# A change to a kernel

A Trainium2 kernel in raw Bass. Each change is traced through the code before it is run; then its result is given, and at the end why.

## The inputs

From the reference program:

~~~python
D_MODEL = 1024
BATCH = 1
SEQ = 1024
DEPTH = 1
DEC_BATCH = 8
DEC_SEQ = 4
PAST_LEN = 8192
PAGE_SIZE = 128
D_MIX = D_MODEL
D_CONV = D_MIX // 2
D_LRU = D_MIX - D_CONV
CONV_GROUPS = 8
LRU_HEADS = 8
LRU_HEAD_DIM = D_LRU // LRU_HEADS
CONV_WIDTH = 31
LRU_CONV_WIDTH = 4
LRU_C = 8.0
D_FF = 2816
D_PLE = 256
D_IN = 2 * D_CONV + 2 * D_LRU
EPS = 1e-6
FFN_RES_WEIGHT = 0.5
kernel_name = "hymba_conformer_rglru_macaron_step"
~~~

The reference program's inputs, by name, type and shape:

~~~text
x_prompt: float32 [1, 1024, 1024]
x_sample: float32 [8, 4, 1024]
cache_conv: float32 [1, 8, 30, 512]
state_lru_conv: float32 [1, 8, 3, 512]
state_lru_h: float32 [1, 8, 512]
p_prompt: float32 [1, 1, 1024, 256]
p_sample: float32 [1, 8, 4, 256]
ffn1_pre_g: float32 [1, 1024]
ffn1_post_g: float32 [1, 1024]
ffn1_w_gu: float32 [1, 1024, 5632]
ffn1_w_down: float32 [1, 2816, 1024]
mix_pre_g: float32 [1, 1024]
mix_post_g: float32 [1, 1024]
w_in: float32 [1, 1024, 2048]
conv_w: float32 [1, 31, 512]
conv_b: float32 [1, 512]
conv_norm_g: float32 [1, 512]
lru_conv_w: float32 [1, 4, 512]
lru_conv_b: float32 [1, 512]
lru_wa: float32 [1, 8, 64, 64]
lru_ba: float32 [1, 512]
lru_wx: float32 [1, 8, 64, 64]
lru_bx: float32 [1, 512]
lru_lambda: float32 [1, 512]
w_out: float32 [1, 1024, 1024]
ffn2_pre_g: float32 [1, 1024]
ffn2_post_g: float32 [1, 1024]
ffn2_w_gu: float32 [1, 1024, 5632]
ffn2_w_down: float32 [1, 2816, 1024]
ple_norm_g: float32 [1, 1024]
ple_w_gate: float32 [1, 1024, 1024]
ple_w_proj: float32 [1, 256, 1024]
ple_post_g: float32 [1, 1024]
~~~

## The kernel

This version passes the check below. Parts that the changes do not touch are left out, as marked.

~~~python
from contextlib import ExitStack
import concourse.bass as bass
from concourse import mybir
F32 = mybir.dt.float32
F32R = mybir.dt.float32r
ALU = mybir.AluOpType
ACT = mybir.ActivationFunctionType
P = 128
D = 1024
KT = D // P
FF = 2816
NJ = 4
PLE = 256
PT = PLE // P
SEQ, NB, DEC = 1024, 8, 4
TOK = SEQ + NB * DEC
NC = 3
C = TOK // NC
LAST = SEQ - 2 * C
CW, LW = 31, 4
CH, LH = CW - 1, LW - 1
TP = 15
EPS = 1e-6
G = 2
NI = FF // P // G
# ... lines 26 to 31 stand in the diff
           ("ffn2_pre_g", 8), ("ffn2_post_g", 8), ("ple_norm_g", 8), ("ple_post_g", 8),
           ("conv_b", 4), ("conv_norm_g", 4), ("lru_conv_b", 4), ("lru_ba", 4), ("lru_bx", 4),
           ("lru_lambda", 4), ("lru_conv_w", 16)]
ROW = {}
for _name, _n in VECTORS:
    ROW[_name] = sum(n for _, n in VECTORS[:len(ROW)])
NROWS = sum(n for _, n in VECTORS)
def ring_plan():
    at, n = {}, 0
# ... lines 41 to 50 left out
    at["ffn", 0] = n - 4 * NC
    assert n == at["ffn", 0] + 4 * NC
    n = at["ffn", 0] + NI * STEP
# ... lines 54 to 80 left out
    for c in range(NC):
        for q in range(4):
            for t in range(4):
# ... lines 84 to 87 left out
                put("ple", c, q, t)
            if (c, q) in ((2, 1), (2, 3)):
                for s in range(6):
                    put("yT", int(q == 3), s)
    for s in range(6):
        put("yT", 2, s)
    return at, n
NORMS = ([("pre1", c, KT) for c in range(NC)]
         + [(n, c, KT) for c in range(NC) for n in ("post1", "pre2")]
         + [("conv", c, NJ) for c in range(NC)]
         + [(n, c, KT) for c in range(NC) for n in ("post2", "pre3")]
         + [(n, c, KT) for c in range(NC) for n in ("post3", "pre4")]
         + [("post4", c, KT) for c in range(NC)])
NORM = {(n, c): i for i, (n, c, _) in enumerate(NORMS)}
TILES = [t for _, _, t in NORMS]
BEHIND = [i for i, (n, _, _) in enumerate(NORMS) if not n.startswith("pre")]
SQ0 = [sum(TILES[:i]) for i in range(len(TILES) + 1)]
ADD0 = [sum(t - 1 for t in TILES[:i]) for i in range(len(TILES) + 1)]
def aux_plan():
    at, n = {}, 0
# ... lines 108 to 121 left out
RING, RING_N = ring_plan()
AUX = aux_plan()
WIDE0 = {"ffn1": 0, "mix": 2 * NI, "ffn2": 2 * NI + 8 + 4 * NC, "ple": 4 * NI + 8 + 4 * NC}
N_WIDE = WIDE0["ple"] + 4 * NC
def gate_at(f, i, c):
    if isinstance(i, int) and i == NI - 1:
# ... lines 128 to 137 stand in the diff
def build(nc, a, out):
    ctx = ExitStack()
    with ctx:
        base = (nc.sbuf_base + 63) // 64 * 64
        at = [base]
        def place(name, shape, dt=F32, offset=None):
            size = 4
            for s in shape[1:]:
                size *= s
            if offset is None:
                offset = at[0]
                at[0] += (size + 31) // 32 * 32
            t = nc.alloc_sbuf_tensor_at(name, [P] + list(shape[1:]), dt, offset=offset)
            return t, offset, offset + (size + 31) // 32 * 32
        def tile(name, shape, dt=F32):
            return place(name, shape, dt)[0]
        x_hi = tile("x_hi", [P, KT, TOK], F32R)
        x_lo = tile("x_lo", [P, KT, TOK], F32R)
        w_hi = [tile(f"w_hi{s}", [P, KT * WIDE], F32R) for s in range(2)]
        w_lo = [tile(f"w_lo{s}", [P, KT * WIDE], F32R) for s in range(2)]
        raw = tile("raw", [P, KT * WIDE])
        rstd_pre = tile("rstd_pre", [P, TOK])
# ... lines 160 to 166 stand in the diff
        half_g = tile("half_g", [P, 2 * KT])
        eps_t = tile("eps_t", [P, 1])
        sp = tile("sp", [P, 8, NJ])
        st_out = tile("st_out", [P, NJ, 36])
# ... lines 171 to 174 left out
        wd_hi, wd_at, _ = place("wd_hi", [P, G * D], F32R)
        wd_lo = tile("wd_lo", [P, G * D], F32R)
        tmp_g, tmp_at, _ = place("tmp_g", [P, 2, C])
# ... lines 178 to 180 left out
        rawd, rawd_at, _ = place("rawd", [P, G * D])
        ffn_end = at[0]
        x_in = place("x_in", [P, 3 * NC - 1, D], offset=pool0)[0]
        x_in8 = place("x_in8", [P, 1, D], offset=wd_at + 4096)[0]
        rows = place("rows", [P, 3 * P], offset=wd_at)[0]
        st_rows = place("st_rows", [P, NJ * P], offset=wd_at + 4 * 3 * P)[0]
        p_in = place("p_in", [P, 3 * NC, PLE], offset=tmp_at)[0]
        y_stage = place("y_stage", [P, 2, D], offset=rawd_at)[0]
        at[0] = pool0
        y_hi, yh_at, _ = place("y_hi", [P, KT, TOK], F32R)
        y_lo, yl_at, _ = place("y_lo", [P, KT, TOK], F32R)
        gp, g_at, _ = place("gp", [P, NJ, CH + SEQ])
        mix_end = at[0]
        gs, _, e = place("gs", [P, NJ, NB, CH + DEC], offset=norm_at)
        assert e <= sq_at
        assert max(ffn_end, mix_end) <= nc.sbuf_usable_end, (ffn_end, mix_end, nc.sbuf_usable_end)
        row = 4 * TOK
        conv = place("conv", [P, NJ, TOK], offset=yl_at)[0]
        hs = place("hs", [P, NJ, TOK], offset=yl_at + 4 * row)[0]
        cache_in = place("cache_in", [P, 2, NJ * P], offset=yl_at + 4 * row)[0]
        gs_new = place("gs_new", [P, NJ, NB * CH], offset=yl_at + 4 * row)[0]
        gate_raw = place("gate_raw", [P, 2, NJ, P], offset=yl_at + 4 * row + 4096)[0]
        cv_stage = place("cv_stage", [P, 3, NJ * P], offset=yl_at + 6 * row)[0]
        ux_p, _, e = place("ux_p", [P, 2, LH + C], offset=yh_at)
        ux_s, _, e = place("ux_s", [P, 2, NB, LH + DEC], offset=e)
        xc_hi, _, e = place("xc_hi", [P, 2, C], F32R, offset=e)
        xc_lo, _, e = place("xc_lo", [P, 2, C], F32R, offset=e)
        diag, _, e = place("diag", [P, TP, P], offset=e)
        assert e <= yh_at + 4 * row
        gw_hi, _, e = place("gw_hi", [P, 2, NJ, P], F32R, offset=yh_at + 4 * row)
        gw_lo, _, e = place("gw_lo", [P, 2, NJ, P], F32R, offset=e)
# ... lines 212 to 218 left out
        oc, _, e = place("oc", [P, KT, C], offset=g_at)
        st_stage, _, e = place("st_stage", [P, NJ * P], offset=e)
        ge, _, e = place("ge", [P, 2, C], offset=e)
        assert e <= mix_end
        ps = ctx.enter_context(nc.psum_tensor("ps", [P, BANKS, 512], F32))
# ... lines 224 to 232 left out
        def rstd_tile(i):
            name, c, _ = NORMS[i]
# ... lines 235 to 244 left out
        def sem(name):
            return ctx.enter_context(nc.semaphore(name))
# ... lines 247 to 249 left out
        psum_full = sem("psum_full")
        psum_free = sem("psum_free")
# ... lines 252 to 255 left out
        wide_lo = sem("wide_lo")
# ... lines 257 to 264 left out
        add_done = sem("add_done")
# ... lines 266 to 268 left out
        x_lo_done = sem("x_lo_done")
# ... lines 270 to 294 left out
        yb_lo_done = sem("yb_lo_done")
# ... lines 296 to 304 left out
        y_out = [sem(f"y_out{s}") for s in range(2)]
# ... lines 306 to 348 left out
        def _(sp_eng):
            eng = sp_eng
            def load_wide(v, src=None):
                src = wide_src(v) if src is None else src
                for h in range(2):
                    if not isinstance(v, int) or v > 0:
                        eng.wait_ge(wide_lo, v * 2 + (h - 1))
# ... lines 356 to 374 left out
            def store(n):
                c, q = divmod(n, 3)
                w, r0 = min(P, C - P * q), C * c + P * q
                eng.wait_ge(psum_free, RING["yT", c, 2 * q + 1] + 1)
                if n == 8:
                    w = LAST - 2 * P
                    eng.dma_start(out["y_sample"].rearrange("b t n -> (b t) n"),
                                  y_stage[w:w + NB * DEC, n % 2, :]).then_inc(y_out[n % 2], 16)
                eng.dma_start(out["y_prompt"][0, r0:r0 + w, :], y_stage[0:w, n % 2, :]
                              ).then_inc(y_out[n % 2], 16)
# ... lines 385 to 396 left out
            eng.wait_ge(psum_full, RING["ffn", 0] + NI * STEP)
# ... lines 398 to 403 left out
            for g, name in enumerate(("lru_wa", "lru_wx")):
                w = a[name][0].rearrange("(j two) r n -> two r j n", two=2)
                for half in range(2):
                    eng.dma_start(gate_raw[64 * half:64 * half + 64, g, :, 64 * half:64 * half + 64],
                                  w[half]).then_inc(gate_in, 16)
# ... lines 409 to 418 left out
            for dst, r in ((out["lconv_p"][0, 0], 0),
                           (out["lconv_s"][0].rearrange("b w n -> (b w) n"), LH),
                           (out["h_p"][0], LH + NB * LH), (out["h_s"][0], LH + NB * LH + 1)):
                eng.dma_start(dst, st_stage[r:r + dst.shape[0], :]).then_inc(states_out, 16)
            for v in range(WIDE0["mix"] + 9, WIDE0["ffn2"] + 2):
                load_wide(v)
            eng.wait_ge(yb_lo_done, 12)
            eng.wait_ge(states_out, 64)
            eng.wait_ge(x_lo_done, 3 * PAIRS + PAIRS)
# ... lines 428 to 444 left out
            for s in range(2):
                eng.wait_ge(y_out[s], (96, 64)[s])
# ... lines 447 to 449 left out
        def _(eng):
# ... lines 451 to 458 left out
        def _(eng):
            def bank(n, ncols=C):
                if n >= BANKS:
                    eng.wait_ge(psum_free, n - BANKS + 1)
                return ps[:, n % BANKS, 0:ncols]
            def bank_at(base_n, off):
                eng.wait_ge(psum_free, base_n + (off - BANKS + 1))
# ... lines 466 to 472 left out
            def tile_product(dst, s, t, c):
# ... lines 474 to 477 left out
                mm.then_inc(psum_full, 1)
            def start_products(n0, specs, c):
                dsts = [bank(n0 + i) for i in range(len(specs))]
                for k in range(KT):
                    eng.wait_ge(psum_free, RING["xT", c, k] + 1)
                    for dst, (s, t) in zip(dsts, specs):
                        wh, wl = wide(s, k, t)
                        mm = passes(dst, wh, wl, x_hi[:, k, cols(c)], x_lo[:, k, cols(c)],
                                    k == 0, k == KT - 1)
                        if k == KT - 1:
                            mm.then_inc(psum_full, 1)
            def norm_sum(name, c):
                i = NORM[name, c]
                n = AUX["norm", i]
                eng.wait_ge(add_done, ADD0[i + 1])
                if n >= 2:
                    eng.wait_ge(aux_free, n - 1)
                for q in range(3):
                    t0 = min(P * q, C - P)
                    mm = eng.matmul(ps_aux[:, n % 2, q:q + 1], ssum[:, i % 2, t0:t0 + P],
                                    ones[:, 0:1], start=True, stop=True)
                mm.then_inc(aux_full, 1)
            def norm_spread(name, c):
                i = NORM[name, c]
                n = AUX["spread", i]
                eng.wait_ge(inv_done, i + 1)
                eng.wait_ge(aux_free, n - 1)
                for q in range(3):
                    w = min(P, C - P * q)
                    mm = eng.matmul(ps_aux[:, n % 2, P * q:P * q + w],
                                    std[:, 4 + q:5 + q].broadcast_to([P, P]), ident[:, P - w:P],
                                    start=True, stop=True)
                mm.then_inc(aux_full, 1)
            def down_products(f, i, c):
                Q, off = NI * NC * G * f, down_at(f, i, c)
                eng.wait_ge(a_lo_done, i * (NC * G) + (Q + 2 * c + 2))
                for m in range(KT):
                    bank_at(i * STEP, off + m)
                    dst = ps[:, (off + m) % BANKS, 0:C]
                    for t in range(G):
                        sl = slice(t * D + m * P, t * D + m * P + P)
                        mm = passes(dst, wd_hi[:, sl], wd_lo[:, sl], a_hi[:, t, cols(c)],
                                    a_lo[:, t, cols(c)], t == 0, t == G - 1)
                    mm.then_inc(psum_full, 1)
# ... lines 522 to 548 stand in the diff
                            if t == 1:
                                norm_sum(post, 0)
                            if t == 2:
                                norm_spread(post, 0)
                        if c == 2:
                            if t == 1:
                                norm_sum(pre, 0)
                            if t == 2:
                                norm_spread(pre, 0)
                                norm_sum(post, 1)
                            if t == 3:
                                norm_spread(post, 1)
                    gate_products(f, i, c, hook)
                    if c == 0:
                        down_ready(f, i)
                    down_products(f, i, c)
            def norms_behind(post, pre):
                def hook(n):
                    if n == 1:
                        norm_sum(pre, 1)
                    if n == 2:
                        norm_spread(pre, 1)
                        norm_sum(post, 2)
                    if n == 3:
                        norm_spread(post, 2)
                return hook
            def to_features(src, n, c, k):
                dst = bank(n)
                for q in range(3):
                    w = min(P, C - P * q)
                    mm = eng.transpose(dst[:, P * q:P * q + w],
                                       src(3 * c + q)[0:w, k * P:k * P + P], ident[0:w, 0:w])
                mm.then_inc(psum_full, 1)
            eng.wait_ge(const_ready, 4)
            for c in range(NC):
# ... lines 584 to 586 left out
                if c == 0:
                    eng.wait_ge(rows_in, 16 * (len(VECTORS) + 3))
                    dst = bank(RING["params"], 512)
                    eng.transpose(dst[:, 0:NROWS], rows[0:NROWS, 0:P], ident[0:NROWS, 0:NROWS])
# ... lines 591 to 595 left out
                    mm.then_inc(psum_full, 1)
                    eng.wait_ge(wide_lo, 2)
                start_products(gate_at(0, 0, c), SPECS[:2], c)
                norm_sum("pre1", c)
                if c == 0:
                    eng.wait_ge(wide_lo, 4)
# ... lines 602 to 610 left out
            eng.wait_ge(wide_lo, 2 * (WIDE0["mix"] + 1))
            behind = norms_behind("post1", "pre2")
            for c in range(NC):
                eng.wait_ge(x_lo_done, PAIRS * (c + 1))
                for n in range(4):
                    if (c, n) == (0, 2):
                        eng.wait_ge(wide_lo, 2 * (WIDE0["mix"] + 2))
# ... lines 618 to 624 left out
            for s in range(2):
                dst = bank(RING["cache", s], 4 * 4 * CH)
# ... lines 627 to 630 left out
                mm.then_inc(psum_full, 1)
# ... lines 632 to 640 left out
            def in_unit(u, behind=None):
                eng.wait_ge(wide_lo, 2 * (WIDE0["mix"] + u + 1))
# ... lines 643 to 647 left out
            def conv_group(j, c):
                dst = bank(RING["conv", j, c])
# ... lines 650 to 662 left out
                mm.then_inc(psum_full, 1)
            def conv_states():
                eng.wait_ge(gs_new_done, 1)
                for s in range(3):
                    n = RING["convout", s]
                    eng.wait_ge(psum_free, n - BANKS + 1)
                    for j in range(NJ):
# ... lines 670 to 672 left out
                        mm = eng.transpose(ps[0:w, n % BANKS, j * P:j * P + P], src, ident[:, :])
                    mm.then_inc(psum_full, 1)
            in_unit(2)
            in_unit(3)
            for x in range(NJ * NC):
                j, c, t = lru_tile(x)
                u = 4 + x // 6
                if x % 6 == 0:
                    eng.wait_ge(wide_lo, 2 * (WIDE0["mix"] + u + 1))
# ... lines 682 to 687 left out
            def gelu_hook(n):
                if n % 4 == 3:
                    norm_sum("conv", n // 4)
                if n % 4 == 0 and n:
                    norm_spread("conv", n // 4 - 1)
# ... lines 693 to 695 left out
            eng.wait_ge(psum_free, n - BANKS + 1)
            for j in range(NJ):
                mm = eng.transpose(ps[0:36, n % BANKS, j * P:j * P + P], st_out[:, j, :], ident[:, :])
            mm.then_inc(psum_full, 1)
            in_unit(7, lambda n: gelu_hook(n + 6))
            def out_unit(c, q):
                v = WIDE0["mix"] + 8 + 4 * c + q
# ... lines 703 to 709 stand in the diff
                        wh, wl = wide(v % 2, k, t)
                        mm = passes(dst, wh, wl, y_hi[:, k, cols(c)], y_lo[:, k, cols(c)],
                                    k == 0, k == KT - 1)
                    mm.then_inc(psum_full, 1)
                    out_norms(c, 2 * q + t)
            def out_norms(c, n):
                if c == 0:
                    if n == 0:
                        norm_spread("conv", 2)
                    return
                if c > 1 and n == 1:
                    norm_sum("pre3", c - 2)
                if n == 2:
                    if c > 1:
                        norm_spread("pre3", c - 2)
                    norm_sum("post2", c - 1)
                if n == 3:
                    norm_spread("post2", c - 1)
            for c in range(NC):
                for q in range(4):
                    out_unit(c, q)
            def hook(c, n):
                if c == 0:
                    out_norms(3, n)
                if (c, n) == (2, 1):
# ... lines 735 to 741 stand in the diff
            def p_to_features():
                eng.wait_ge(p_read, 16 * 10)
                for c in range(NC):
                    for k in range(PT):
                        to_features(lambda i: p_in[:, i, :], RING["pT", c, k], c, k)
            behind = norms_behind("post3", "pre4")
            def ple_unit(c, q):
                v = WIDE0["ple"] + 4 * c + q
                eng.wait_ge(wide_lo, 2 * (v + 1))
                if q == 0:
                    eng.wait_ge(x_lo_done, 6 * PAIRS + PAIRS * (c + 1))
                for t in range(2):
                    tile_product(bank(RING["ple", c, q, t]), v % 2, t, c)
# ... lines 755 to 762 stand in the diff
                for t in range(2):
                    dst = bank(RING["ple", c, q, 2 + t])
                    for k in range(PT):
                        sl = slice(k * D + (2 * q + t) * P, k * D + (2 * q + t) * P + P)
                        mm = passes(dst, wd_hi[:, sl], wd_lo[:, sl], a_hi[:, k, cols(c)],
                                    a_lo[:, k, cols(c)], k == 0, k == PT - 1)
                    mm.then_inc(psum_full, 1)
            def to_tokens(c):
                for q in range(3):
                    w = min(P, C - P * q)
                    for half in range(2):
                        n = RING["yT", c, 2 * q + half]
                        eng.wait_ge(psum_free, n - BANKS + 1)
                        for k in range(4):
                            kk = 4 * half + k
                            eng.wait_ge(y_fin, PAIRS * c + kk // 2 + 1)
                            mm = eng.transpose(ps[0:w, n % BANKS, k * P:k * P + P],
                                               acc[:, kk, C * c + P * q:C * c + P * q + w],
                                               ident[:, :])
                        mm.then_inc(psum_full, 1)
# ... lines 783 to 786 left out
            norm_sum("pre4", 2)
            ple_unit(1, 2)
            norm_spread("pre4", 2)
            norm_sum("post4", 0)
            ple_unit(1, 3)
            norm_spread("post4", 0)
            ple_unit(2, 0)
            ple_unit(2, 1)
            norm_sum("post4", 1)
            to_tokens(0)
            ple_unit(2, 2)
            norm_spread("post4", 1)
            ple_unit(2, 3)
            norm_sum("post4", 2)
            norm_spread("post4", 2)
# ... lines 802 to 804 left out
        def _(eng):
# ... lines 806 to 810 left out
            def split_half(v, h, s=None, gain=None, last_use=None):
                if s is None:
                    s, gain = v % 2, wide_gain(v)
                if last_use is None and v >= 2:
                    last_use = wide_last_use(v - 2)
                if last_use is not None and h == 0:
                    eng.wait_ge(psum_full, last_use)
                eng.wait_ge(raw_in[h], v * 16 + 16)
                if gain is None:
# ... lines 820 to 829 left out
            def split_down(d, last_use=None):
                if last_use is not None:
                    eng.wait_ge(psum_full, last_use)
                eng.wait_ge(rawd_in, d * 16 + 16)
                eng.activation(wd_hi[:, :], rawd[:, :], ACT.Copy).then_inc(down_hi, 1)
            def square(i, m, src, src_sem=None, count=None):
                if src_sem is not None:
                    eng.wait_ge(src_sem, count)
                if m == 0:
                    if i > 1:
# ... lines 840 to 848 stand in the diff
                n = AUX["norm", i]
                eng.wait_ge(aux_full, n + 1)
                if i > 0:
# ... lines 852 to 863 left out
            def apply_pair(name, c, x0, src, q):
                i = NORM[name, c]
                eng.wait_ge(x_new, x0 + PAIRS * c + q + 1)
# ... lines 867 to 870 left out
            def silu(f, i, c, h):
                R, Q = RING["ffn", f], NI * NC * G * f
                q, n = NC * G * i + (Q + 2 * c + h), STEP * i + (gate_at(f, i, c) + h)
                eng.wait_ge(psum_free, n + 1)
                if f or not isinstance(i, int) or i or c:
                    eng.wait_ge(prod_done, q - 1)
                eng.activation(tmp_s[:, h, :], tmp_g[:, h, :], ACT.Silu).then_inc(silu_done, 1)
            def hidden_hi(f, i, c, h):
                R, Q = RING["ffn", f], NI * NC * G * f
                eng.wait_ge(prod_done, NC * G * i + (Q + 2 * c + h + 1))
                if not isinstance(i, int) or i:
                    eng.wait_ge(psum_full, STEP * i + (R - STEP + 4 * NC + KT * (c + 1)))
                eng.activation(a_hi[:, h, cols(c)], tmp_a[:, h, :], ACT.Copy).then_inc(a_hi_done, 1)
            def hidden_chunk(f, i, c, next_half, hook=None):
                hook = hook or (lambda at: None)
                silu(f, i, c, 0)
                hook("g0")
                silu(f, i, c, 1)
                hook("g1")
                hook("u0")
                last = isinstance(i, int) and i == NI - 1
                if c == 2 and not last:
                    next_half(0, 0)
                hidden_hi(f, i, c, 0)
                if c == 2 and not last:
                    next_half(0, 1)
                hidden_hi(f, i, c, 1)
                if c == 2 and last:
                    next_half(0, 0)
                    next_half(0, 1)
                hook("lo")
# ... lines 902 to 913 left out
            def ffn_step(f, i, hook=None):
                for c in range(NC):
                    hidden_chunk(f, i, c, halves(f, i), hook and (lambda at: hook(c, at)))
                    if c == 0:
                        down_hi_part(f, i)
                for h in range(2):
                    halves(f, i)(1, h)
# ... lines 921 to 923 left out
                    def hook(at):
                        if c == 0 and at == "g0":
                            down_hi_part(f, i)
                        if c == 1 and at == "g1":
                            root(post, 0)
                            spread(post, 0)
                        if c == 2 and at == "u0":
                            root(pre, 0)
                            spread(pre, 0)
                            root(post, 1)
                            spread(post, 1)
# ... lines 935 to 953 left out
            for c in range(NC):
                for k in range(KT):
                    n = RING["xT", c, k]
                    eng.wait_ge(psum_full, n + 1)
# ... lines 958 to 974 left out
            def p_to_features():
                for c in range(NC):
                    for k in range(PT):
                        n = RING["pT", c, k]
                        eng.wait_ge(psum_full, n + 1)
                        eng.activation(a_hi[:, k, cols(c)], ps[:, n % BANKS, 0:C], ACT.Copy
                                       ).then_inc(pt_hi, 1)
# ... lines 982 to 1034 left out
            def diagonals(j):
                for tap in range(TP):
                    if j and tap < TP - 1:
                        eng.wait_ge(diag_free, (TP - 1) * (j - 1) + tap + 1)
                    elif j:
                        eng.wait_ge(psum_full, RING["conv", j - 1, 2] + 1)
# ... lines 1041 to 1096 left out
            def oc_copy(c, m):
                n = RING["wout", c, m]
                eng.wait_ge(psum_full, n + 1)
# ... lines 1100 to 1103 left out
            def behind_out(c, m):
# ... lines 1105 to 1112 left out
                for q in {4: (0,), 5: (1,), 7: (2, 3)}.get(m, ()):
                    apply_pair("pre3", c - 1, 3 * PAIRS, oc_tile, q)
# ... lines 1115 to 1124 left out
            def hook(c, at):
                if (c, at) == (0, "u0"):
                    for m in (1, 2, 3):
                        behind_out(3, m)
                if c < 2 and at == "lo":
                    for q in (2 * c, 2 * c + 1):
                        apply_pair("pre3", 2, 3 * PAIRS, oc_tile, q)
                if (c, at) == (1, "lo"):
                    root("pre3", 2)
                    spread("pre3", 2)
            ffn_step(1, 0, hook)
            with eng.Fori(1, NI - 1) as i:
                ffn_step(1, i)
            ffn_last(1, "post3", "pre4", 6 * PAIRS)
            def gate_unit(c, q, hook=None):
                for t in range(2):
                    eng.wait_ge(psum_free, RING["ple", c, q, t] + 1)
# ... lines 1142 to 1145 left out
                v = WIDE0["ple"] + 4 * c + q + 2
                if v < N_WIDE:
                    split_wide(v)
            def z_squares(c):
                i = NORM["post4", c]
                for m in range(KT):
                    square(i, m, acc[:, m, cols(c)], psum_free,
                           RING["ple", c, m // 2, 2 + m % 2] + 1)
# ... lines 1154 to 1164 stand in the diff
            split_down(2 * NI, RING["ffn", 1] + NI * STEP)
            gate_unit(0, 0, p_to_features)
            root("pre4", 1)
            gate_unit(0, 1, lambda: spread("pre4", 1))
            root("post3", 2)
            spread("post3", 2)
            for q in range(4):
                apply_pair("pre4", 2, 6 * PAIRS, acc_tile, q)
# ... lines 1173 to 1177 left out
            root("post4", 0)
            gate_unit(1, 3)
            spread("post4", 0)
            gate_unit(2, 0)
# ... lines 1182 to 1187 stand in the diff
            z_squares(2)
            root("post4", 2)
            spread("post4", 2)
            stage_out(1)
            stage_out(2)
        @block.vector
        def _(eng):
# ... lines 1195 to 1202 left out
            def bank(n):
                eng.wait_ge(psum_full, n + 1)
                return ps[:, n % BANKS, 0:C]
            def bank_at(reg, n):
                eng.wait_ge(psum_full, reg + (n + 1))
                return ps[:, n % BANKS, 0:C]
            def split_tile(v, k, s=None, gain=None):
                if s is None:
                    s, gain = v % 2, wide_gain(v)
                h = k // 4
                if k % 4 == 0:
                    eng.wait_ge(wide_hi, v * 2 + (h + 1))
                    if gain is None:
                        sl = slice(h * HALF, (h + 1) * HALF)
                        eng.tensor_tensor(w_lo[s][:, sl], raw[:, sl], f32(w_hi[s][:, sl]),
                                          ALU.subtract).then_inc(wide_lo, 1)
                if gain is None:
# ... lines 1220 to 1223 left out
                if k % 4 == 3:
                    ins.then_inc(wide_lo, 1)
# ... lines 1226 to 1231 left out
            def split_down(d):
                eng.wait_ge(down_hi, d + 1)
                eng.tensor_tensor(wd_lo[:, :], rawd[:, :], f32(wd_hi[:, :]), ALU.subtract
                                  ).then_inc(down_lo, 1)
            def add_square(i, m):
# ... lines 1237 to 1243 stand in the diff
                for m in range(1, TILES[i]):
                    add_square(i, m)
            def invert(name, c):
                i = NORM[name, c]
                eng.wait_ge(aux_free, AUX["norm", i] + 1)
                if i:
                    eng.wait_ge(aux_full, AUX["spread", i - 1] + 1)
                eng.reciprocal(std[:, 4:7], std[:, 0:3]).then_inc(inv_done, 1)
# ... lines 1252 to 1255 left out
            def apply_pair(post, c, x0, src, gain, pre, q):
# ... lines 1257 to 1260 left out
                for h in range(2):
                    t = src(c, m + h)[:, 0, :]
                    n = mark(eng.scalar_tensor_tensor(t, t, gain(m + h),
                                                      f32(x_hi[:, m + h, cols(c)]),
                                                      ALU.mult, ALU.add))
                eng.wait_ge(dve_own, n)
                eng.tensor_tensor(two, two, f32(x_lo[:, m:m + 2, cols(c)]), ALU.add
                                  ).then_inc(x_new if pre else y_fin, 1)
                for p in ((q - 1, q) if q == 3 else (q - 1,)):
                    if pre and p >= 0:
                        eng.wait_ge(x_hi_done, x0 + PAIRS * c + p + 1)
                        eng.tensor_tensor(x_lo[:, 2 * p:2 * p + 2, cols(c)], src(c, 2 * p, 2),
                                          f32(x_hi[:, 2 * p:2 * p + 2, cols(c)]), ALU.subtract
                                          ).then_inc(x_lo_done, 1)
# ... lines 1275 to 1277 left out
            def scaled(f, i, c, h, up):
                R, Q = RING["ffn", f], NI * NC * G * f
                q, off = NC * G * i + (Q + 2 * c + h), gate_at(f, i, c) + 2 * up + h
                src = bank_at(i * STEP, off)
                if f or not isinstance(i, int) or i or c:
# ... lines 1283 to 1299 left out
            def hidden_chunk(f, i, c, next_tile, hook=None):
                hook = hook or (lambda at: None)
                if isinstance(i, int) and i == 0:
                    rstd(f"pre{1 + 2 * f}", c)
                scaled(f, i, c, 0, 0)
                hook("g0")
                scaled(f, i, c, 1, 0)
                hook("g1")
                scaled(f, i, c, 0, 1)
                hook("u0")
                last = isinstance(i, int) and i == NI - 1
                if c == 2 and not last:
                    for k in range(4):
                        next_tile(0, k)
                scaled(f, i, c, 1, 1)
                hidden(f, i, c, 0)
                hidden(f, i, c, 1)
                if c == 2 and not last:
                    for k in range(4, 8):
                        next_tile(0, k)
                hidden_lo(f, i, c, 0)
                hidden_lo(f, i, c, 1)
                if c == 2 and last:
                    for k in range(8):
                        next_tile(0, k)
                hook("lo")
            def tiles(f, i):
                def next_tile(s, k):
                    V = WIDE0[f"ffn{f + 1}"]
                    if isinstance(i, int) and i == NI - 1:
                        split_tile(V + 2 * NI + s, k)
                    else:
                        split_tile(i * 2 + (V + 2 + s), k, s, f"ffn{f + 1}_pre_g")
                return next_tile
            def down(f, i, c, m):
                off = down_at(f, i, c) + m
                src = bank_at(i * STEP, off)
                if isinstance(i, int) and i == 0:
                    eng.tensor_copy(acc[:, m, cols(c)], src).then_inc(psum_free, 1)
                    return
                before = down_at(f, None, c) + m - STEP
                eng.wait_ge(psum_free, STEP * i + (before + 1))
                eng.tensor_tensor(acc[:, m, cols(c)], src, acc[:, m, cols(c)], ALU.add
                                  ).then_inc(psum_free, 1)
            def ffn_step(f, i, hook=None):
                for c in range(NC):
                    hidden_chunk(f, i, c, tiles(f, i), hook and (lambda at: hook(c, at)))
                    if c == 0:
                        split_down(i + NI * f)
                down_sums(f, i)
# ... lines 1350 to 1363 left out
                    def hook(at):
                        if c == 0 and at == "g0":
                            split_down(i + NI * f)
                        if c and at == "g1":
                            invert(*((post, 0) if c == 1 else (pre, 0)))
                        if c == 2 and at == "u0":
                            invert(post, 1)
# ... lines 1371 to 1381 left out
            def p_to_features():
                for c in range(NC):
                    for k in range(PT):
                        n = RING["pT", c, k]
                        eng.wait_ge(pt_hi, PT * c + k + 1)
                        eng.tensor_tensor(a_lo[:, k, cols(c)], ps[:, n % BANKS, 0:C],
                                          f32(a_hi[:, k, cols(c)]), ALU.subtract
                                          ).then_inc(psum_free, 1)
            def vectors():
                eng.wait_ge(psum_full, RING["params"] + 1)
# ... lines 1392 to 1466 left out
            def glu_mult(k, c, j):
                eng.wait_ge(sig_done, k + 1)
                w = parts(c)
                dst = gp[:, j, CH + C * c:CH + C * c + w]
                ins = eng.tensor_tensor(dst, dst, glu[:, k % 2, 0:w], ALU.mult)
                if c == 2:
                    dst = gs[:, j, :, CH:CH + DEC]
# ... lines 1474 to 1489 left out
            def hook(t):
                if t == 1:
                    invert("pre2", 1)
                if t == 2:
                    invert("post1", 2)
# ... lines 1495 to 1500 left out
            eng.wait_ge(psum_full, RING["ffn", 0] + NI * STEP)
            eng.memset(gate_raw[:, :, :, :], 0.0).then_inc(gate_zero, 1)
            n_hist = mark(eng.memset(gp[:, :, 0:CH], 0.0))
            for s in range(2):
                n = RING["cache", s]
                eng.wait_ge(psum_full, n + 1)
                for j in range(NJ):
                    ins = eng.tensor_copy(
                        gs[:, j, 4 * s:4 * s + 4, 0:CH],
                        ps[:, n % BANKS, j * 4 * CH:(j + 1) * 4 * CH].rearrange(
# ... lines 1511 to 1519 left out
            def conv_taps(count):
                own_taps = CW - TP
                for n in range(conv_n[0], min(conv_n[0] + count, own_taps * NJ)):
                    j, tap = divmod(n, own_taps)
                    tap += TP
                    if tap == TP:
                        eng.wait_ge(glu_done, 6 * (j // 2 + 1))
                    dst_p, src_p = conv[:, j, 0:SEQ], gp[:, j, tap:tap + SEQ]
                    dst_s = conv[:, j, SEQ:TOK].rearrange("p (b t) -> p b t", b=NB)
                    src_s = gs[:, j, :, tap:tap + DEC]
                    for part, (dst, src) in enumerate(((dst_p, src_p), (dst_s, src_s))):
                        if tap == TP:
                            ins = eng.tensor_scalar(dst, src, conv_w(tap, j), vec("conv_b", j),
                                                    ALU.mult, ALU.add)
                        else:
                            eng.wait_ge(conv_step, 2 * n - 1 + part)
                            ins = eng.scalar_tensor_tensor(dst, src, conv_w(tap, j), dst,
                                                           ALU.mult, ALU.add)
                        ins.then_inc(conv_step, 1)
                    conv_n[0] = n + 1
            def conv_join(j, c):
# ... lines 1541 to 1543 left out
                eng.tensor_tensor(conv[:, j, cols(c)], src, conv[:, j, cols(c)], ALU.add
                                  ).then_inc(psum_free, 1)
            for c in range(NC):
                for t in range(2):
                    value(RING["in", 2, c, t], c, 2 + t)
                    conv_taps(2)
            split_wide(WIDE0["mix"] + 4)
# ... lines 1551 to 1557 stand in the diff
            def conv_states():
                for s in range(3):
                    n = RING["convout", s]
                    w = CH if s == 0 else 4 * CH
                    eng.wait_ge(psum_full, n + 1)
                    eng.tensor_copy(cv_stage[0:w, s, :], ps[0:w, n % BANKS, :]
# ... lines 1564 to 1618 left out
            def lru_one_minus(x):
                eng.wait_ge(lru_act, 3 * x + 3)
                eng.scalar_tensor_tensor(lru_q[:, :], lru_q[:, :], 1.0, lru_r[:, :], ALU.add,
                                         ALU.mult).then_inc(lru_gain, 1)
            def lru_scan(x):
# ... lines 1624 to 1635 left out
                ins = eng.tensor_tensor_scan(hs[:, j, C * c:C * c + w], lru_a[:, 0:w],
                                             lru_i[:, 0:w], first, ALU.mult, ALU.add)
                if c == 2:
                    mark(ins)
                    for b in range(NB):
                        o = LAST + DEC * b
                        ins = eng.tensor_tensor_scan(
                            hs[:, j, C * c + o:C * c + o + DEC], lru_a[:, o:o + DEC],
                            lru_i[:, o:o + DEC], st_in(j, 24 + b, 25 + b), ALU.mult, ALU.add)
# ... lines 1645 to 1648 left out
                        st_out[:, j, n_st + 1:n_st + 1 + NB],
                        hs[:, j, SEQ:TOK].rearrange("p (b t) -> p b t", b=NB)[:, :, DEC - 1])
                ins.then_inc(scan_done, 1)
            for x in range(12):
# ... lines 1653 to 1659 stand in the diff
                    continue
                lru_scan(x - 1)
                conv_join(x // NC, x % NC)
                if x == 5:
                    split_wide(WIDE0["mix"] + 6)
            def gelu_in(n):
                j, c, t = lru_tile(n)
                src = bank(RING["in", 6 + n // 6, c, t])
                if n >= 2:
                    eng.wait_ge(yb_lo_done, n - 1)
# ... lines 1670 to 1677 left out
            def yb_lo(n):
                j, c, t = lru_tile(n)
                eng.wait_ge(yb_hi_done, n + 1)
                eng.tensor_tensor(y_lo[:, NJ + j, cols(c)], ge[:, n % 2, :],
                                  f32(y_hi[:, NJ + j, cols(c)]), ALU.subtract
                                  ).then_inc(yb_lo_done, 1)
# ... lines 1684 to 1696 left out
            for n in range(12):
# ... lines 1698 to 1700 left out
                if n == 6:
                    split_wide(WIDE0["mix"] + 8)
                    k = RING["state"]
                    eng.wait_ge(psum_full, k + 1)
                    eng.tensor_copy(st_stage[0:36, :], ps[0:36, k % BANKS, :]).then_inc(psum_free, 1)
# ... lines 1706 to 1713 left out
                if part == 3:
                    invert("conv", c)
# ... lines 1716 to 1726 left out
            def out_pair(c, q):
                apply_pair("post2", c, 3 * PAIRS, oc_tile, mix_gain, "pre3", q)
            for c in range(NC):
                for q in range(4):
                    split_wide(WIDE0["mix"] + 8 + 4 * c + q + 2)
                    if c > 1 and q == 0:
                        invert("pre3", c - 2)
                    if c and q == 0:
                        invert("post2", c - 1)
# ... lines 1736 to 1740 left out
            def hook(c, at):
                if (c, at) == (0, "g1"):
                    invert("pre3", 1)
                if (c, at) == (0, "u0"):
                    invert("post2", 2)
                if c < 2 and at == "lo":
                    out_pair(2, 2 * c)
                    out_pair(2, 2 * c + 1)
# ... lines 1749 to 1755 stand in the diff
            split_down(2 * NI)
            def ple_unit(c, q):
                for t in range(2):
                    src = bank(RING["ple", c, q, t])
                    eng.tensor_tensor(acc[:, 2 * q + t, cols(c)], src, rstd("pre4", c), ALU.mult
                                      ).then_inc(psum_free, 1)
                if (c, q) == (0, 0):
                    p_to_features()
                for t in range(2):
                    n = 8 * c + 2 * q + t
                    src = bank(RING["ple", c, q, 2 + t])
                    eng.wait_ge(gate_sig, n + 1)
                    z = acc[:, 2 * q + t, cols(c)]
                    eng.tensor_tensor(z, src, z, ALU.mult).then_inc(psum_free, 1)
                v = WIDE0["ple"] + 4 * c + q + 2
                if v < N_WIDE:
# ... lines 1772 to 1787 stand in the diff
            invert("post3", 2)
            for q in range(4):
                apply_pair("post3", 2, 6 * PAIRS, acc_tile, half_gain(1), "pre4", q)
                ple_unit(*divmod(q + 2, 4))
            invert("pre4", 2)
            add_squares("post4", 0)
            ple_unit(1, 2)
            invert("post4", 0)
# ... lines 1796 to 1798 left out
            ple_unit(2, 0)
            finish(0, 2)
            finish(0, 3)
# ... lines 1802 to 1808 stand in the diff
            ple_unit(2, 3)
            add_squares("post4", 2)
            invert("post4", 2)
# ... lines 1812 to 1845 left out
~~~

## The check

Each version is built for the chip and then run in the instruction-level simulator with its race detector on. The run must end, and the outputs must be finite and agree with the reference within bounds. A version can fail by a data race, a semaphore race, a deadlock, NaN or inf, wrong values, a read of memory that it has not written, or a refusal by the build. The simulator fills memory that was never written with NaN and refuses most reads of bytes that still belong to an earlier tile. The race detector takes semaphore waits and drains, with what follows from them, as order. Queue order serves between TensorE's matmuls and transposes, except in the row-tile case below; on another engine it does not order a compute instruction's write after an earlier compute instruction's read, whatever the distance. It also counts as data races, when nothing orders them, two engines on one PSUM bank and 32-partition quadrant, reads included; two matmuls from different row tiles of one tiling mode into one bank and quadrant; and two Pool instructions in which different Q7 cores both read or both write the same 16 partitions, the cores being counted from each operand's start partition. A wait on an engine's compute instruction covers its earlier compute instructions. Most reads of SBUF or PSUM bytes last written under another tensor's name are refused, padding included.

## Change 1, to the kernel above

~~~diff
--- before.py
+++ after.py
@@ -26,6 +26,7 @@
 WIDE = 256
 HALF = KT * WIDE // 2
 PAIRS = KT // 2
+SQ = 3
 BANKS = 6
 STEP = NC * (2 * G + KT)
 VECTORS = [("ffn1_pre_g", 8), ("ffn1_post_g", 8), ("mix_pre_g", 8), ("mix_post_g", 8),
@@ -128,10 +129,14 @@
         return RING["ffn", f] + (4 + KT) * c
     if isinstance(i, int) and i == 0 and f == 0:
         return RING["ffn", f] + 4 * c - KT * (NC - 1 - c)
+    if isinstance(i, int) and i == 0 and c == NC - 1:
+        return RING["ffn", f] + (4 + KT) * c
     return RING["ffn", f] + 4 * c
 def down_at(f, i, c):
     if isinstance(i, int) and i == NI - 1:
         return RING["ffn", f] + (4 + KT) * c + 4
+    if isinstance(i, int) and i == 0 and f == 1 and c < NC - 1:
+        return RING["ffn", f] + 4 * (NC - 1) + KT * c
     return RING["ffn", f] + 4 * NC + KT * c
 def cols(c):
     return slice(C * c, C * c + C)
@@ -160,7 +165,7 @@
         rstd_post, norm_at, _ = place("rstd_post", [P, 2, C])
         ssum = tile("ssum", [P, 2, C])
         std = tile("std", [P, 8])
-        sq, sq_at, _ = place("sq", [P, 2, C])
+        sq, sq_at, _ = place("sq", [P, SQ, C])
         ident = tile("ident", [P, P])
         ones = tile("ones", [P, P])
         params = tile("params", [P, 3 * P])
@@ -522,27 +527,34 @@
             SPECS = [(0, 0), (0, 1), (1, 0), (1, 1)]
             def gate_products(f, i, c, hook=None):
                 for t, (s, h) in enumerate(SPECS):
+                    if c == 0 and h == 0:
+                        wide_ready(f, i, s)
                     off = gate_at(f, i, c) + t
                     bank_at(i * STEP, off)
                     tile_product(ps[:, off % BANKS, 0:C], s, h, c)
                     if hook:
                         hook(c, t)
-            def wide_ready(f, i):
-                eng.wait_ge(wide_lo, i * 4 + (2 * WIDE0[f"ffn{f + 1}"] + 4))
+            def wide_ready(f, i, s):
+                eng.wait_ge(wide_lo, i * 4 + (2 * WIDE0[f"ffn{f + 1}"] + 2 * (s + 1)))
             def down_ready(f, i):
                 eng.wait_ge(down_lo, i + (NI * f + 1))
-            def ffn_step(f, i, x0=None, hook=None):
-                wide_ready(f, i)
+            def ffn_step(f, i):
                 for c in range(NC):
-                    if x0 is not None:
-                        eng.wait_ge(x_lo_done, x0 + PAIRS * (c + 1))
-                    gate_products(f, i, c, hook)
+                    gate_products(f, i, c)
                 down_ready(f, i)
                 for c in range(NC):
                     down_products(f, i, c)
+            def ffn_first(f, x0, hook):
+                for c in range(NC):
+                    eng.wait_ge(x_lo_done, x0 + PAIRS * (c + 1))
+                    gate_products(f, 0, c, hook)
+                    if c == 1:
+                        down_ready(f, 0)
+                        down_products(f, 0, 0)
+                        down_products(f, 0, 1)
+                down_products(f, 0, 2)
             def ffn_last(f, post, pre):
                 i = NI - 1
-                wide_ready(f, i)
                 for c in range(NC):
                     def hook(c, t):
                         if c == 1:
@@ -703,7 +715,7 @@
                 eng.wait_ge(wide_lo, 2 * (v + 1))
                 if q == 0:
                     eng.wait_ge(yc_lo_done, NJ * (c + 1))
-                    eng.wait_ge(yb_lo_done, 12)
+                    eng.wait_ge(yb_lo_done, 8 + 2 * c)
                 for t in range(2):
                     dst = bank(RING["wout", c, 2 * q + t])
                     for k in range(KT):
@@ -735,7 +747,7 @@
                     norm_sum("pre3", 2)
                 if (c, n) == (2, 2):
                     norm_spread("pre3", 2)
-            ffn_step(1, 0, 3 * PAIRS, hook)
+            ffn_first(1, 3 * PAIRS, hook)
             with eng.Fori(1, NI - 1) as i:
                 ffn_step(1, i)
             ffn_last(1, "post3", "pre4")
@@ -755,8 +767,8 @@
                     if (c, t) == (0, 0) and q in (1, 2):
                         behind(1 + q)
                 if (c, q) == (0, 0):
+                    p_to_features()
                     behind(1)
-                    p_to_features()
                 if (c, q) == (0, 0):
                     eng.wait_ge(down_lo, 2 * NI + 1)
                     eng.wait_ge(psum_free, RING["pT", 2, 1] + 1)
@@ -840,9 +852,10 @@
                         eng.wait_ge(aux_full, AUX["norm", i - 2] + 1)
                     dst = ssum[:, i % 2, :]
                 else:
-                    if ADD0[i] + max(0, m - 2) > 0:
-                        eng.wait_ge(add_done, ADD0[i] + max(0, m - 2))
-                    dst = sq[:, m % 2, :]
+                    n = ADD0[i] + m - 1
+                    if n >= SQ:
+                        eng.wait_ge(add_done, n - SQ + 1)
+                    dst = sq[:, n % SQ, :]
                 eng.activation(dst, src, ACT.Square).then_inc(sq_done, 1)
             def root(name, c):
                 i = NORM[name, c]
@@ -1154,11 +1167,12 @@
             def stage_out(c):
                 for q in range(3):
                     w, n = min(P, C - P * q), 3 * c + q
-                    eng.wait_ge(y_out[n % 2], 16 * (n // 2))
+                    if n >= 2:
+                        eng.wait_ge(y_out[n % 2], 16 * (n // 2))
                     for half in range(2):
                         k = RING["yT", c, 2 * q + half]
                         eng.wait_ge(psum_full, k + 1)
-                        if (c, q, half) == (1, 0, 0):
+                        if q + half == 0:
                             eng.wait_ge(psum_free, k)
                         eng.activation(y_stage[0:w, n % 2, 512 * half:512 * half + 512],
                                        ps[0:w, k % BANKS, :], ACT.Copy).then_inc(psum_free, 1)
@@ -1182,6 +1196,7 @@
             z_squares(1)
             gate_unit(2, 1)
             root("post4", 1)
+            stage_out(0)
             gate_unit(2, 2)
             spread("post4", 1)
             gate_unit(2, 3)
@@ -1237,7 +1252,8 @@
                 eng.wait_ge(sq_done, SQ0[i] + m + 1)
                 if ADD0[i] + m - 1 > 0:
                     eng.wait_ge(add_done, ADD0[i] + m - 1)
-                eng.tensor_tensor(ssum[:, i % 2, :], ssum[:, i % 2, :], sq[:, m % 2, :], ALU.add
+                eng.tensor_tensor(ssum[:, i % 2, :], ssum[:, i % 2, :], sq[:, (ADD0[i] + m - 1) % SQ, :],
+                                  ALU.add
                                   ).then_inc(add_done, 1)
             def add_squares(name, c):
                 i = NORM[name, c]
@@ -1551,7 +1567,7 @@
             for c in range(NC):
                 for t in range(2):
                     glu_gate(RING["in", 3, c, t], c, 2 + t)
-                    conv_taps(2)
+                    conv_taps(1)
                     eng.wait_ge(psum_free, RING["in", 2, c, t] + 1)
                     glu_mult(6 + 2 * c + t, c, 2 + t)
             split_wide(WIDE0["mix"] + 5)
@@ -1653,7 +1669,7 @@
                 lru_front(x)
                 if x:
                     lru_one_minus(x - 1)
-                conv_taps(4)
+                conv_taps(5)
                 if x == 0:
                     conv_join(0, 0)
                     conv_states()
@@ -1749,7 +1765,17 @@
                 if (c, at) == (1, "lo"):
                     invert("pre3", 2)
             eng.wait_ge(psum_free, RING["ffn", 1])
-            ffn_step(1, 0, hook)
+            for c in range(NC):
+                hidden_chunk(1, 0, c, tiles(1, 0), lambda at: hook(c, at))
+                if c == 0:
+                    split_down(NI)
+                if c == 1:
+                    for d in range(2):
+                        for m in range(KT):
+                            down(1, 0, d, m)
+            for m in range(KT):
+                down(1, 0, 2, m)
+                tiles(1, 0)(1, m)
             with eng.Fori(1, NI - 1) as i:
                 ffn_step(1, i)
             ffn_last(1, "post3", "pre4", 6 * PAIRS)
@@ -1772,16 +1798,6 @@
                     split_wide(v)
             def finish(c, q):
                 apply_pair("post4", c, None, acc_tile, lambda m: vec("ple_post_g", m), None, q)
-            def stage_out(c):
-                for q in range(3):
-                    w, n = min(P, C - P * q), 3 * c + q
-                    if n >= 2:
-                        eng.wait_ge(y_out[n % 2], 16 * (n // 2))
-                    for half in range(2):
-                        k = RING["yT", c, 2 * q + half]
-                        eng.wait_ge(psum_full, k + 1)
-                        eng.tensor_copy(y_stage[0:w, n % 2, 512 * half:512 * half + 512],
-                                        ps[0:w, k % BANKS, :]).then_inc(psum_free, 1)
             ple_unit(0, 0)
             invert("pre4", 1)
             ple_unit(0, 1)
@@ -1802,7 +1818,7 @@
             add_squares("post4", 1)
             ple_unit(2, 1)
             invert("post4", 1)
-            stage_out(0)
+            eng.wait_ge(psum_free, RING["ple", 2, 2, 0])
             ple_unit(2, 2)
             finish(1, 0)
             finish(1, 1)
~~~

### Trace

1. The hunks, in order.
- `SQ = 3` is new.
- `gate_at` and `down_at` get new ring places for f=1, i=0.
- `sq` grows from two slots to `SQ`.
- PE: `wide_ready` is now per slot, and `ffn_step` loses `x0` and `hook`. A new `ffn_first` puts `down_products` for chunks 0 and 1 before the gates of chunk 2.
- PE: the `yb_lo_done` wait in `out_unit` becomes `8 + 2 * c`.
- PE: `ffn_first(1, 3 * PAIRS, hook)` is called, and `p_to_features()` moves ahead of `behind(1)`.
- Scalar: `square` indexes `sq` by global add number. `stage_out` serves all chunks and gains `stage_out(0)`.
- Vector: `add_square` takes the new slot, and `conv_taps` counts become 1 and 5. Step 0 of FFN 2 is written out with early `down` calls. `stage_out` is removed, with one psum_free wait in its place.

2. Space. C = 1056/3 = 352, so `sq` grows by 1408 bytes. The printed fixed tiles are:
- x_hi and x_lo 67584, w_hi and w_lo 32768, raw 8192, rstd_pre 4224
- rstd_post, ssum and std 5664, sq 4224, ident and ones 1024, params 1536
- half_g, eps_t, sp and st_out 800

The total is 126016. The mix pool is 33792·2 + 16864 = 84448, giving 210464 before the base. The Trainium skill gives about 208 KiB usable, which is 212992. Lines 171 to 174 and the base value are left out, so whether this fits is left open. `gs` takes 4352 bytes, below the 5664 bytes from norm_at to sq_at.

3. `sq` rotation. Square n writes slot n%3 after `add_done >= n - 2`. The add that last read that slot is number n-3, whose increment brings the count to n-2. n=3 waits 1, n=4 waits 2. The vector side uses `(ADD0[i] + m - 1) % SQ`, the same number. The wait and the slot agree.

4. `yb_lo_done`. Twelve tiles run with u = 6 + n//6, so chunk c of the second unit ends at n = 6 + 2c + 1. The count is then 8 + 2c: 8, 10, 12. That covers all four y_lo tiles of the chunk.

5. `conv_taps`. The total needed is 16·4 = 64. The value loop gives 12 and the glu loop now gives 6, so 18. Then 5 per x follows. The join of j=0 at x=0 has 23 (needs 16), j=1 at x=3 has 38 (32), j=2 at x=6 has 53 (48), and j=3 at x=9 has all 64 (64). Each join finds its taps issued.

6. Ring places for f=1, i=0, with R = RING["ffn",1].
- gates c0 R+0..3, gates c1 R+4..7
- down 0 R+8..15, down 1 R+16..23
- gates c2 R+24..27, down 2 R+28..35

PE in `ffn_first` runs in that order, and so does the vector code. For i=1, `down` waits on psum_free up to R+12+8c+m+1, at or past the true place, and all of step 0 precedes it on the vector queue. `hidden_hi` for i=1 waits R+20, R+28, R+36 against ends at R+16, R+24, R+36. The numbering holds.

7. Do the hooks still fit the new order? The vector hook, unchanged, holds `if (c, at) == (1, "lo"): invert("pre3", 2)`. `hidden_chunk(1, 0, 1, ...)` calls it at its end, before the new `if c == 1:` block with `down(1, 0, d, m)`. `invert` begins with `eng.wait_ge(aux_free, AUX["norm", i] + 1)`. That aux bank is filled by PE's `norm_sum("pre3", 2)`, and the scalar `root` waits `aux_full, n + 1` for it.

8. Where does PE issue that norm_sum? Its hook has `if (c, n) == (2, 1): norm_sum("pre3", 2)`, so after the second gate product of chunk 2, place R+25. In `ffn_first`, PE must first pass `down_products(f, 0, 0)` and `down_products(f, 0, 1)`, places R+8 to R+23.

9. Can PE get through those with the vector queue held in `invert`? `bank_at` waits psum_free >= place - 5. At the invert the vector has freed the gate places R+0..R+7, so psum_free is at most R+8. PE's a_lo_done waits for chunk 0 are met, since `hidden_lo` came before `hook("lo")`. Place R+13 (m=5) needs R+8, which is met. Place R+14 (m=6) needs R+9. Place R+8 is released only by `down(1, 0, 0, 0)`, which stands on the vector queue behind `invert("pre3", 2)`.

10. Is there another releaser or a way past? Scalar at (1, "lo") calls `root("pre3", 2)` and waits on the same aux_full. Its later work releases nothing in this range. The sync engine only loads. The ring closes: vector waits for scalar's root, scalar for PE's norm_sum, and PE for a bank that the vector frees later. In the old order PE went from R+7 straight to the chunk 2 gates at R+8 and R+9, within six banks, and reached the norm_sum. The new order moves it behind sixteen down products. No timing avoids this.

11. Remaining places. The per-slot `wide_ready` counts 2·WIDE0+2 and +4 match two increments per half of a slot. The `stage_out` move keeps `psum_full` before each read, and ACT may read PSUM and write SBUF. The psum_free wait `RING["ple", 2, 2, 0]` on vector keeps increments ordered after scalar's six. All of this lies after the stall.

12. Weighing. The step 9 cycle is met on every schedule, in FFN 2 step 0. Earlier changed places (sq, yb_lo_done, conv_taps) hold. The only earlier risk is the SBUF total, which appears to fit. The forecast is a hang: PE stopped at place R+14, vector at the aux_free wait, scalar at aux_full.

Verdict before the run: it deadlocks (chance of passing: 3 in 100).

### Result

The version deadlocked.

~~~text
DeadlockException: Deadlock detected!
simulate(): machine quiescent with 29 timeline(s) still parked — deadlock:
  core 0 I-11883: parked on SemWait { wait: SyncWait { sync_type: semaphore, id: 108, ant_name: Some("aux_free"), wait_mode: sem_ge_imm, wait_value: Some(59), wait_reg: None }, receive_overhead_ns: 11 }
  core 0 I-13158: parked on SemWait { wait: SyncWait { sync_type: semaphore, id: 96, ant_name: Some("barrier_Pool_Activation_PE_DVE_SP_gather"), wait_mode: sem_ge_imm, wait_value: Some(4), wait_reg: None }, receive_overhead_ns: 8 }
  core 0 I-316: parked on SemWait { wait: SyncWait { sync_type: semaphore, id: 112, ant_name: Some("wide_lo"), wait_mode: sem_ge_imm, wait_value: Some(89), wait_reg: None }, receive_overhead_ns: 0 }
  core 0 I-4877: parked on SemWait { wait: SyncWait { sync_type: semaphore, id: 106, ant_name: Some("psum_free"), wait_mode: sem_ge_imm, wait_value: Some(520), wait_reg: None }, receive_overhead_ns: 29 }
  core 0 I-8618: park
~~~

## Trying a fix

Steps 7 to 10 found this fault. The `aux_free` 59 wait is the vector's `invert("pre3", 2)`; the `psum_free` 520 wait is PE's R+9, with R likely 511. The rest of the message is cut. The inversion must follow the early `down` calls, so PE keeps its new order.

~~~diff
--- before.py
+++ after.py
@@ -1763,6 +1763,4 @@
                     out_pair(2, 2 * c)
                     out_pair(2, 2 * c + 1)
-                if (c, at) == (1, "lo"):
-                    invert("pre3", 2)
             eng.wait_ge(psum_free, RING["ffn", 1])
             for c in range(NC):
@@ -1774,4 +1772,5 @@
                         for m in range(KT):
                             down(1, 0, d, m)
+                    invert("pre3", 2)
             for m in range(KT):
                 down(1, 0, 2, m)
~~~

The vector now frees R+8 to R+23 first, so PE can pass places R+24 and R+25, issue the norm sum and feed `root`; the inversion then lets PE spread before chunk 2 needs its rstd. Scalar's early `root` holds nothing those downs need. The open risk is a left-out weight reuse count in `halves` that may still assume chunk 2 gates at R+8, or a fault in the moved `stage_out`. Both look likely sound. Chance of passing: 80 in 100.

The patched version passed the check.

The run bears out the deadlock cause and shows no second fault; the patched version was not run on a chip. The patch cures the cycle and keeps the new PE order. It gives up the early inversion, now behind sixteen `down` calls. PE could perhaps instead issue norm_sum and norm_spread before its down products; that was not tried. "before chunk 2 needs its rstd" is false: the vector asks right after `invert`, while the spread follows R+26. R = 511 and the doubt about `halves` were guesses at left-out lines.

## Why change 1 failed

Each queue is in order, and the waits in the code form a ring, so no timing breaks it. Before the change, chunk 2's first two gate places needed only banks that the gate work had already freed, which kept the norm sum within PE's reach. A chip would hang too, as the Trainium skill's "Debugging Trainium Hangs" lists unsatisfiable semaphore waits as a cause of hangs; not run.

The trace in hindsight. Steps 7 to 10 decided it. Step 11 is false in "two increments per half of a slot": `split_tile` increments `wide_lo` once per half, so two per slot, which is what `2 * (s + 1)` counts. Its closing "All of this lies after the stall" is false too: `gate_products` calls the per-slot `wide_ready` in FFN 1 and for chunk 0 in `ffn_first`, before PE stops. In step 10, "The sync engine only loads" is false as worded, since that queue also stores the states and `y_stage`; the printed parts of that queue show no release of a PSUM place. The run reached the simulator, so the build accepted the SBUF total left open in step 2. Step 4 leaned on the left-out `lru_tile` order, and step 2 on left-out tiles. Neither the `sq` rotation nor the tap counts are changed by the repair, and the patched version passed with them.

To carry over. When work is moved ahead of a hook in a ring of PSUM banks, list for each engine what it must release before the hook's cross-engine wait, and compare that with how many places the producer must pass to reach the matching signal.
